# A change to a kernel

A Trainium2 kernel in raw Bass. Each change is traced through the code before it is run; then its result is given, and at the end why.

## The inputs

From the reference program:

~~~python
D_MODEL = 1024
BATCH = 1
SEQ = 1024
DEPTH = 1
HEAD_DIM = 64
MIX_WIDTH = D_MODEL
RWKV_WIDTH = 3 * D_MODEL // 8
LRU_WIDTH = D_MODEL // 4
SBA_WIDTH = MIX_WIDTH - RWKV_WIDTH - LRU_WIDTH
RWKV_HEADS = RWKV_WIDTH // HEAD_DIM
LRU_BLOCKS = LRU_WIDTH // HEAD_DIM
SBA_HEADS = SBA_WIDTH // HEAD_DIM
DECAY_RANK = 64
ICLR_RANK = 64
GATE_RANK = 128
RWKV_GN_EPS = 64e-5
CONV_WIDTH = 4
LRU_C = 8.0
SBA_BLOCK = 128
RWKV_COLS = 3 * RWKV_WIDTH + DECAY_RANK + ICLR_RANK + GATE_RANK
LRU_COLS = 2 * LRU_WIDTH
SBA_COLS = 3 * SBA_WIDTH
IN_COLS = RWKV_COLS + LRU_COLS + SBA_COLS
N_EXPERTS = 16
N_GROUPS = 4
EXPERTS_PER_GROUP = N_EXPERTS // N_GROUPS
TOP_K = 2
D_EXPERT = 512
MOE_BLOCK = 256
ALPHA = (2.0 * DEPTH) ** 0.25
BETA = (8.0 * DEPTH) ** -0.25
LN_EPS = 1e-5
RMS_EPS = 1e-6
kernel_name = 'hymba_rwkv7_rglru_stickbreak_grouped_moe'
~~~

The reference program's inputs, by name, type and shape:

~~~text
x: float32 [1, 1024, 1024]
w_in: float32 [1, 1024, 3072]
shift_mu: float32 [1, 1408]
rwkv_w0: float32 [1, 384]
rwkv_w_up: float32 [1, 64, 384]
rwkv_a0: float32 [1, 384]
rwkv_a_up: float32 [1, 64, 384]
rwkv_g_up: float32 [1, 128, 384]
rwkv_k_k: float32 [1, 384]
rwkv_k_a: float32 [1, 384]
rwkv_r_k: float32 [1, 384]
rwkv_ln_g: float32 [1, 384]
rwkv_ln_b: float32 [1, 384]
lru_conv_w: float32 [1, 4, 256]
lru_conv_b: float32 [1, 256]
lru_wa: float32 [1, 4, 64, 64]
lru_ba: float32 [1, 256]
lru_wx: float32 [1, 4, 64, 64]
lru_bx: float32 [1, 256]
lru_lambda: float32 [1, 256]
lru_norm_g: float32 [1, 256]
sba_norm_g: float32 [1, 384]
w_out: float32 [1, 1024, 1024]
ln1_g: float32 [1, 1024]
ln1_b: float32 [1, 1024]
ln2_g: float32 [1, 1024]
ln2_b: float32 [1, 1024]
router_w: float32 [1024, 16]
router_b: float32 [16]
exp_w_gate: float32 [1, 16, 1024, 512]
exp_w_up: float32 [1, 16, 1024, 512]
exp_w_down: float32 [1, 16, 512, 1024]
~~~

## The kernel

This version passes the check below. Parts that the changes do not touch are left out, as marked.

~~~python
import math
from contextlib import ExitStack
import concourse.bass as bass
from concourse import mybir
F32 = mybir.dt.float32
BF16 = mybir.dt.bfloat16
I32 = mybir.dt.int32
U32 = mybir.dt.uint32
U8 = mybir.dt.uint8
ALU = mybir.AluOpType
ACT = mybir.ActivationFunctionType
AX = mybir.AxisListType
D = 1024
S = 1024
P = 128
NT = S // P
KT = D // P
# ... lines 18 to 21 left out
RW_T, LRU_T, SBA_T = 11, 4, 6
RW_END = LRU_T + RW_T
CT = RW_T + LRU_T + SBA_T
V_COL = CT * P
IN_COLS = V_COL + SBA_W
HB = 512
# ... lines 28 to 33 left out
ROWS = S + P
NPE = E_N // 2
MAXR = 2 * S // C + NPE
def wait(e, sem, v):
    if v > 0:
        e.wait_ge(sem, v)
def layer_kernel(nc, t, out):
    ctx = ExitStack()
    with ctx:
# ... lines 43 to 54 left out
        restart = sb("restart", [P, S], BF16)
# ... lines 56 to 60 left out
        pc = sb("pc", [P, NPAIR, S // C])
        carry = sb("carry", [P, 2])
        RK = sb("RK", [P, RW_T + 6, S])
        RW = RK[:, 0:RW_T, :]
        KB = RK[:, RW_T:RW_T + 6, :]
        YT = sb("YT", [P, KT, S])
        SQ = sb("SQ", [P, 9, S])
        XS = sb("XS", [P, 12, S])
        TT = sb("TT", [P, 3, S])
# ... lines 70 to 77 left out
        V_CW, V_CB, V_BA, V_BX, V_LAM, V_LG = vcol(8), vcol(2), vcol(2), vcol(2), vcol(2), vcol(2)
        V_L1G, V_L1B = vcol(KT), vcol(KT)
        V_LAST = nvec[0]
        V_NMU, V_NKA = vcol(RW_T), vcol(3)
        V_C, V_NC, V_L1 = vcol(2), vcol(2), vcol(2)
        assert nvec[0] <= 96
        def v1(i):
            return vec[:, i:i + 1]
        PS = [ctx.enter_context(nc.psum_tensor(f"PS{i}", [P, 2 * HB], F32)) for i in range(4)]
        s_const = sem("consts_loaded")
        s_derived = sem("derived_consts_dve")
        s_lamc = sem("lambda_steps_act")
        s_masks = sem("masks_built_pool")
        s_masksd = sem("masks_built_dve")
        s_x = [sem(f"x_or_sums_loaded{i}") for i in range(NT)]
        s_w = [sem(f"w_in_loaded{i}") for i in range(4)]
        s_pp = sem("proj_in_psum")
        s_pa = sem("shift_kept_by_act")
        s_pd = sem("shift_done_by_dve")
        s_pe = sem("proj_copied_by_act")
        s_ts, s_ss = sem("x_sums_dve"), sem("weight_sums_pool")
        s_mp, s_me, s_md = sem("quarter_products_in_psum"), sem("quarters_copied_act"), sem("quarters_added_dve")
        s_ld, s_la, s_lp = sem("lru_dve"), sem("lru_act"), sem("lru_pe")
        s_rd, s_ra, s_rp = sem("rwkv_dve"), sem("rwkv_act"), sem("rwkv_pe")
        s_pq, s_pk, s_pz, s_pm = [sem(f"delta_{x}_in_psum") for x in ("products", "rows", "z", "level")]
        s_pt, s_pu, s_pw, s_pf = [sem(f"delta_{x}_in_psum") for x in ("inverse", "inverse_transposed", "wy", "fh")]
        s_pj, s_ps = [sem(f"delta_{x}_in_psum") for x in ("jg", "state")]
        s_px = sem("inverse_start_in_psum")
        s_ks = sem("keys_turned_pool")
        s_mk, s_tok, s_zc, s_m1 = [sem(f"delta_{x}") for x in ("products_masked", "rows_copied", "z_copied", "level_copied")]
        s_wy, s_hf, s_jg, s_st, s_so = [sem(f"delta_{x}") for x in ("wy_copied", "fh_added", "jg_copied", "state", "out")]
        s_mo, s_dec = sem("delta_rows_decayed"), sem("delta_decay_diagonals")
        s_wo, s_rc, s_op = sem("w_out_loaded"), sem("router_consts_loaded"), sem("mixed_in_psum")
        s_xr = [sem(f"x_rows_loaded{i}") for i in range(6)]
        s_n1d, s_n1a = sem("norm1_dve"), sem("norm1_act")
        s_x1p, s_x1t, s_lg = sem("residual_transposed"), sem("residualT_copied"), sem("raw_logits_in_psum")
        s_rtw, s_csp, s_csd = sem("router_weights_scaled"), sem("router_sums_in_psum"), sem("router_consts_dve")
        s_lgt, s_lgd = sem("logit_shift"), sem("logits_done")
        s_rpool, s_q, s_qd, s_qa, s_qp = [sem(f"router_{x}") for x in ("pool", "chain", "dve", "act", "pe")]
        s_tab = sem("block_table_ready")
        s_gh, s_gp, s_gates = sem("gate_one_hots"), sem("gates_in_psum"), sem("block_gates_ready")
        s_acc, s_put, s_gc = sem("sums_initialized"), sem("scatter_tokens_picked"), sem("block_gate_picked")
        s_hot, s_idp, s_idx, s_x1d = [sem(x) for x in ("dispatch_one_hots", "tokens_in_psum", "block_tokens", "x1_stored")]
        s_pick = sem("block_tokens_picked")
        s_third = [sem(f"weight_thirds_loaded{k}") for k in range(5)]
        s_xg, s_xgp, s_ta, s_td = sem("block_rows"), sem("block_transposed"), sem("xgT_act"), sem("xgT_dve")
        s_g1, s_u1, s_si, s_hd = sem("gate_in_psum"), sem("up_in_psum"), sem("silu_done"), sem("hidden_done")
        s_htp, s_htd, s_y1 = sem("hidden_transposed"), sem("hiddenT_copied"), sem("down_in_psum")
        s_hd2, s_htp2, s_hta = sem("hidden_done_2"), sem("hidden_transposed_2"), sem("hiddenT_copied_2_act")
        s_ya, s_yd, s_ys = sem("y_act"), sem("y_dve"), sem("y_stored")
        s_tick = [sem("sp_passed_wait"), sem("pool_passed_wait")]
        s_l2, s_n2a, s_out, s_scaled = sem("norm2_consts"), sem("norm2_act"), sem("out_stored"), sem("x1_scaled")
        s_f1, s_f2, s_f3, s_f4 = [sem(f"norm2_{x}") for x in ("moments_dve", "moments_act", "times_gain", "plus_bias")]
        s_init = sem("identities_set")
        s_tl, s_ul = sem("inverse_level"), sem("inverse_transposed_level")
        s_bz, s_bx, s_bv = sem("z_in_psum"), sem("attn_transposed"), sem("attn_v_in_psum")
        s_bc = sem("attn_carry_kept")
        s_bd, s_ba, s_bt, s_bo = sem("attn_dve"), sem("attn_act"), sem("attnT_copied"), sem("attn_out_copied")
        s_ns = sem("head_squares_act")
        s_na, s_np, s_nd = sem("head_norm_act"), sem("head_norm_pe"), sem("head_norm_dve")
        s_fm, s_fg, s_fq = [sem(f"rwkv_norm_{x}_in_psum") for x in ("means", "gates", "squares")]
        s_f1d, s_f2d, s_f3d, s_f4d = [sem(f"rwkv_norm_{x}") for x in ("centered", "scaled", "biased", "gated")]
        s_fa, s_fb, s_wo2 = sem("rwkv_norm_squared"), sem("rwkv_norm_root"), sem("w_out_late_loaded")
        const_loads = [(vec[:, 0:V_LAST], t["vecs"]), (w_up[:, :], t["lora_up"]), (g_up[:, :], t["g_up"]),
                       (lru_w[:, :, :, :], t["lru_w"])]
        CONSTS = 16 * len(const_loads)
        block = ctx.enter_context(nc.Block())
        def proj_sp(e):
            for ct in range(CT):
# ... lines 147 to 159 stand in the diff
        def weights_of(p):
            n = FIRST_PAIR + 2 * p
            a, b = [XS[:, 8 + (n + i) % 4, :] for i in range(2)]
            s1, s2, s4 = [WSUM[:, p % 2, i, :] for i in range(3)]
            return n, a[:, 0:HB], a[:, HB:S], b[:, 0:HB], b[:, HB:S], s1, s2, s4
        def pair_rows(p):
# ... lines 166 to 179 stand in the diff
                wait(e, s_w[(n + i) % 4], 16 * ((n + i) // 4 + 1))
            if p >= 2:
                wait(e, s_pp, n - 2)
            e.tensor_tensor(s1, b1, b2, ALU.add).then_inc(s_ss, 1)
            wait(e, s_ss, 4 * p + 1)
            e.tensor_tensor(s2, s1, a1, ALU.subtract).then_inc(s_ss, 1)
            wait(e, s_ss, 4 * p + 2)
# ... lines 187 to 193 stand in the diff
            def product(i, left, right):
# ... lines 195 to 221 stand in the diff
            A, B = pair_rows(p)
            wait(e, s_mp, 5 * p + 1)
            wait(e, s_pd, r)
            e.copy(A[:, 0:HB], quarter(p, 0)).then_inc(s_me, 1)
            after(n)
            after(n + 1)
            if r >= 0:
                wait(e, s_derived, 1)
                wait(e, s_md, 7 * (p + 1))
                for i, x in enumerate((A, B)):
                    e.activation(RW[:, r + i, :], x, ACT.Identity, scale=v1(V_NMU + r + i)).then_inc(s_pa, 1)
        def pair_dve(e, p, after):
            n, r = FIRST_PAIR + 2 * p, FIRST_PAIR + 2 * p - LRU_T
            A, B = pair_rows(p)
            d0 = 7 * p
            def add(to, i, other):
# ... lines 238 to 248 stand in the diff
            wait(e, s_mp, 5 * p + 5)
            wait(e, s_md, d0 + 3)
            add(B[:, HB:S], 4, B[:, 0:HB])
            add(A[:, HB:S], 4, A[:, HB:S])
            after(n + 1)
            wait(e, s_pp, n + 1)
            wait(e, s_md, d0 + 5)
            add(B[:, 0:HB], 5, B[:, 0:HB])
            wait(e, s_pp, n + 2)
            add(A[:, HB:S], 6, A[:, HB:S])
            if r >= 0:
                for i, x in enumerate((A, B)):
                    wait(e, s_pa, r + i + 1)
                    e.scalar_tensor_tensor(RW[:, r + i, 1:S], x[:, 0:S - 1], v1(V_MU + r + i), RW[:, r + i, 1:S],
                                           ALU.mult, ALU.add).then_inc(s_pd, 1)
        def pair_at(n):
            p = (n - FIRST_PAIR) // 2
            return p if (n - FIRST_PAIR) % 2 == 0 and 0 <= p < PAIRS else None
        def paired(n):
            return FIRST_PAIR <= n < FIRST_PAIR + 2 * PAIRS
        def proj_free(e, n):
            m = n - 2
            if paired(m):
                wait(e, s_md, 7 * PAIRS - 1)
# ... lines 273 to 279 stand in the diff
            if n < CT:
                wait(e, s_w[n % 4], 16 * (n // 4 + 1))
                for half in range(2):
                    if half and paired(n - 2):
                        wait(e, s_md, 7 * PAIRS)
                    for kt in range(KT):
                        if n == 0 and half == 0:
                            wait(e, s_x[kt], 16)
                        m = e.matmul(acc[:, half * HB:(half + 1) * HB], XS[:, 8 + n % 4, kt * P:(kt + 1) * P],
                                     XS[:, kt, half * HB:(half + 1) * HB], start=kt == 0, stop=kt == KT - 1)
            else:
                i = n - CT
                if i == 0:
                    for k in range(1, 4):
                        wait(e, s_w[k], 16 * (CT // 4 + 1))
                wv = XS[:, 9:12, :].rearrange("p a b -> p (a b)").rearrange("p (k c) -> p k c", k=KT)
                for kt in range(KT):
                    m = e.matmul(acc[:, 0:SBA_W], XS[:, kt, i * P:(i + 1) * P], wv[:, kt, :],
                                 start=kt == 0, stop=kt == KT - 1)
            m.then_inc(s_pp, 1)
        def proj_act(e, n):
            wait(e, s_pp, n + 1)
            if n < LRU_T:
                e.copy(YT[:, 3 + n, :], PS[n % 2][:, :]).then_inc(s_pe, 1)
            elif n < RW_END:
                r = n - LRU_T
                wait(e, s_derived, 1)
                e.activation(RW[:, r, :], PS[n % 2][:, :], ACT.Identity, scale=v1(V_NMU + r)).then_inc(s_pa, 1)
            elif n < RW_END + NPAIR:
                e.mul(SQ[:, n - RW_END, :], PS[n % 2][:, :], HD ** -0.5).then_inc(s_pe, 1)
            elif n < CT:
                e.copy(SQ[:, n - RW_END, :], PS[n % 2][:, :]).then_inc(s_pe, 1)
            else:
                e.copy(SV[:, n - CT, :], PS[n % 2][:, 0:SBA_W]).then_inc(s_pe, 1)
        def proj_dve(e, r):
            wait(e, s_pa, r + 1)
            e.scalar_tensor_tensor(RW[:, r, 1:S], PS[(r + LRU_T) % 2][:, 0:S - 1], v1(V_MU + r), RW[:, r, 1:S],
                                   ALU.mult, ALU.add).then_inc(s_pd, 1)
        LD, LA, LP = 14, 12, 3
        def exp_ln(e):
            e.preload_act_table_set("natural_log_exp_and_others")
        def lru_bufs(u):
            return KB[:, 3 * u, :], KB[:, 3 * u + 1, :], KB[:, 3 * u + 2, :], TT[:, u, :], YT[:, 3 + u, :], YT[:, 5 + u, :]
        def lru_dve(e, u):
            A, B, Cc, Dd, G, X = lru_bufs(u)
            n = [u * LD]
            def step(ins):
                ins.then_inc(s_ld, 1)
                n[0] += 1
# ... lines 329 to 336 stand in the diff
                own()
                step(e.scalar_tensor_tensor(A[:, back:S], X[:, 0:S - back], v1(V_CW + 2 * (3 - back) + u),
                                            A[:, back:S], ALU.mult, ALU.add))
            yield
            wait(e, s_la, u * LA + 1)
            own()
            step(e.tensor_scalar(B, B, 0.044715, 1.0, ALU.mult, ALU.add))
            own()
            step(e.tensor_tensor(B, B, G, ALU.mult))
            wait(e, s_la, u * LA + 2)
            own()
            step(e.scalar_tensor_tensor(G, B, 1.0, G, ALU.add, ALU.mult))
            wait(e, s_la, u * LA + 4)
            own()
            step(e.tensor_tensor(Dd, Dd, A, ALU.mult))
            yield
            wait(e, s_la, u * LA + 5)
            own()
            step(e.tensor_scalar_max(B, B, 2.0 ** -62))
            wait(e, s_la, u * LA + 8)
            own()
            step(e.tensor_tensor(A, X, A, ALU.subtract))
            wait(e, s_la, u * LA + 9)
            own()
            step(e.tensor_tensor(Dd, Dd, A, ALU.mult))
            own()
            step(e.tensor_tensor_scan(A, Cc, Dd, 0.0, ALU.mult, ALU.add))
            own()
            step(e.scalar_tensor_tensor(A, G, 0.5, A, ALU.mult, ALU.mult))
            yield
            wait(e, s_la, u * LA + 12)
            own()
            step(e.scalar_tensor_tensor(G, A, v1(V_LG + u), B, ALU.mult, ALU.mult))
# ... lines 370 to 377 stand in the diff
                wait(e, s_la, u * LA + 1)
                e.activation(B, B, ACT.Tanh, scale=0.7978845608028654).then_inc(s_la, 1)
                wait(e, s_lp, u * LP + 1)
                wait(e, s_la, u * LA + 2)
                e.activation(Cc, PS[2][:, :], ACT.Sigmoid, bias=v1(V_BA + u)).then_inc(s_la, 1)
                wait(e, s_lp, u * LP + 2)
                wait(e, s_la, u * LA + 3)
                e.activation(Dd, PS[3][:, :], ACT.Sigmoid, bias=v1(V_BX + u)).then_inc(s_la, 1)
                wait(e, s_ld, u * LD + 7)
                wait(e, s_masksd, 1)
                wait(e, s_la, u * LA + 4)
                e.activation(B, Cc, ACT.Tanh, scale=v1(V_C + u)).then_inc(s_la, 1)
                return
            if part == 2:
                wait(e, s_lp, u * LP + 3)
                wait(e, s_la, u * LA + 10)
                e.activation(B, PS[2][:, :], ACT.Ln, scale=1.0 / HD, bias=consts[:, 0:1]).then_inc(s_la, 1)
                wait(e, s_la, u * LA + 11)
                e.activation(B, B, ACT.Exp, scale=-0.5).then_inc(s_la, 1)
                return
            exp_ln(e)
            wait(e, s_la, u * LA + 5)
            e.activation(Cc, Cc, ACT.Exp, scale=v1(V_NC + u)).then_inc(s_la, 1)
            wait(e, s_ld, u * LD + 9)
            wait(e, s_la, u * LA + 6)
            e.activation(A, B, ACT.Ln, bias=1.0).then_inc(s_la, 1)
            wait(e, s_la, u * LA + 7)
            e.activation(X, B, ACT.Ln, scale=2.0).then_inc(s_la, 1)
            wait(e, s_ld, u * LD + 10)
            wait(e, s_la, u * LA + 8)
            e.activation(A, A, ACT.Exp, scale=0.5).then_inc(s_la, 1)
            wait(e, s_ld, u * LD + 13)
            wait(e, s_la, u * LA + 9)
            e.activation(B, A, ACT.Square).then_inc(s_la, 1)
        def heads_sum(e, acc, src):
            for half in range(2):
                m = e.matmul(acc[:, half * HB:(half + 1) * HB], head_ones[:, :], src[:, half * HB:(half + 1) * HB],
                             start=True, stop=True)
            return m
        def lru_pe(e, u, part):
            A, B = lru_bufs(u)[0:2]
            if part < 2:
                if part == 0:
                    wait(e, s_masksd, 1)
                    wait(e, s_const, CONSTS)
                    wait(e, s_ld, u * LD + 4)
                    wait(e, s_la, (u - 1) * LA + 11 if u else 0)
                for half in range(2):
                    for b in range(2):
                        q = slice(b * HD, (b + 1) * HD)
                        m = e.matmul(PS[2 + part][q, half * HB:(half + 1) * HB], lru_w[q, part, u, :],
                                     A[q, half * HB:(half + 1) * HB], start=True, stop=True)
                m.then_inc(s_lp, 1)
                return
            wait(e, s_la, u * LA + 10)
            heads_sum(e, PS[2], B).then_inc(s_lp, 1)
        RD, RA, RP = 14, 8, 4
        def rw_bufs(g):
            T = [TT[:, i, :] for i in range(3)] if g != 1 else [YT[:, 5 + i, :] for i in range(3)]
            return T + [KB[:, g, :], KB[:, 3 + g, :], YT[:, g, :], RW[:, g, :], RW[:, 3 + g, :], RW[:, 6 + g, :]]
        def rw_pre_act(e):
            wait(e, s_pd, RW_T)
            e.activation(RW[0:HD, 9, :], RW[0:HD, 9, :], ACT.Tanh)
            e.activation(RW[:, 10, :], RW[:, 10, :], ACT.Sigmoid).then_inc(s_ra, 1)
        def rw_act(e, g, part):
            T1, T2, T3, K, B, Y, r, k, v = rw_bufs(g)
            a0, d0, p0 = g * RA + 1, g * RD, g * RP
            if part == 0:
                if g == 0:
# ... lines 447 to 474 left out
        def rw_dve(e, g):
# ... lines 476 to 490 left out
            step(e.tensor_tensor(T1, T2, T1, ALU.subtract))
# ... lines 492 to 512 left out
            step(e.tensor_copy(pc[:, g, :], T3[:, C - 1:S:C]))
# ... lines 514 to 555 left out
        def masks_dve(e):
# ... lines 557 to 566 left out
            step(e.memset(restart[:, 0:S:C], 0.0))
# ... lines 568 to 575 left out
            step(e.tensor_tensor(dff, jf, ip, ALU.subtract))
# ... lines 577 to 623 left out
        Eb = [lay(S) for _ in range(2)]
        ATb = [lay(S) for _ in range(2)]
        assert off[0] <= 12 * S
# ... lines 627 to 636 left out
        def mats_pool(e):
            for b in range(NB):
                tk, _ = tile_of(b)
                wait(e, s_rd, RD * NPAIR)
                if b == 0:
                    wait(e, s_pp, CT + NT)
# ... lines 643 to 674 left out
        def in_quarters(e, acc, product):
            for g, h, n, c, r, q in QUARTERS:
                to, left, right = product(g, h, n, c, r, q)
# ... lines 678 to 894 left out
                for _ in range(PIECES[k] - (lead if k == 0 else 0)):
                    piece(e, j)
                    j += 1
                if b == NB - 1:
                    beside(e, k)
        ITEMS = [(half, g) for half in range(2) for g in range(NPAIR)]
        def item(j):
            half, g = ITEMS[j]
            t = slice(half * HB, (half + 1) * HB)
            return g, t, KB[:, g, t], YT[:, g, t], TT[:, 1, (j % 2) * HB:(j % 2 + 1) * HB], RB(j % 2), RB(2 + j % 2)
        def rnorm_means(e, j):
            g, t, O, Y, x, bank, squares = item(j)
            wait(e, s_so, 2 * NB)
            wait(e, s_hf, NB)
            wait(e, s_f4d, j - 1)
            e.matmul(bank, head_ones[:, :], O, start=True, stop=True).then_inc(s_fm, 1)
        def rnorm_gates(e, j):
            g, t, O, Y, x, bank, squares = item(j)
            wait(e, s_f1d, j + 1)
            e.matmul(bank, g_up[:, g * P:(g + 1) * P], RW[:, 10, t], start=True, stop=True).then_inc(s_fg, 1)
            wait(e, s_jg, NB)
            wait(e, s_fa, j + 1)
            wait(e, s_f2d, j - 1)
            e.matmul(squares, head_ones[:, :], x, start=True, stop=True).then_inc(s_fq, 1)
        def rnorm_square(e, j):
            g, t, O, Y, x, bank, squares = item(j)
            wait(e, s_f1d, j + 1)
            wait(e, s_f2d, j - 1)
            e.activation(x, O, ACT.Square).then_inc(s_fa, 1)
        def rnorm_root(e, j):
            g, t, O, Y, x, bank, squares = item(j)
            wait(e, s_fq, j + 1)
            e.activation(x, squares, ACT.Ln, scale=1.0 / HD, bias=consts[:, 2:3]).then_inc(s_fb, 1)
            wait(e, s_fb, 2 * j + 1)
            e.activation(x, x, ACT.Exp, scale=-0.5).then_inc(s_fb, 1)
        def rnorm_center(e, j):
            g, t, O, Y, x, bank, squares = item(j)
            wait(e, s_fm, j + 1)
            e.scalar_tensor_tensor(O, bank, -1.0 / HD, O, ALU.mult, ALU.add).then_inc(s_f1d, 1)
        def rnorm_finish(e, j):
            g, t, O, Y, x, bank, squares = item(j)
            wait(e, s_f1d, j + 1)
            wait(e, s_fb, 2 * (j + 1))
            e.scalar_tensor_tensor(O, O, v1(V_LNG + g), x, ALU.mult, ALU.mult).then_inc(s_f2d, 1)
            wait(e, s_f2d, j + 1)
            e.scalar_tensor_tensor(Y, O, v1(V_LNB + g), Y, ALU.add, ALU.add).then_inc(s_f3d, 1)
            wait(e, s_f3d, j + 1)
            wait(e, s_fg, j + 1)
            e.tensor_tensor(Y, Y, bank, ALU.mult).then_inc(s_f4d, 1)
        Rl = TT[:, 0, :]
        SPANS = []
        for n in range(NPAIR * NT):
            i = n % NT // 2 if n % 2 == 0 else NT - 1 - n % NT // 2
            kv = (i + 1) * P
            cuts = [(HB, kv), (0, HB)] if kv > HB else [(0, kv)]
            SPANS += [(n, n // NT, i, lo, hi, lo == cuts[0][0], lo == 0) for lo, hi in cuts]
        NU = len(SPANS)
        BD, BA = 3, 2
        two = lambda x: x.rearrange("p (h c) -> p h c", h=2)
        Z, R2 = two(PS[0][:, :]), two(Rl)
        E2, AT2 = [two(x) for x in Eb], [two(x) for x in ATb]
        BETA2 = two(TT[:, 1, :])
        carried = [sum(1 + (x[4] - x[3] == P) for x in SPANS[:u] if not x[6]) for u in range(NU + 1)]
        heads = [(hh, slice(hh * HD, (hh + 1) * HD)) for hh in range(2)]
        def sba_pe(e, j):
            step = j % KINDS
            u = j // KINDS - (2, 3, 2, 0, 2)[step]
            if not 0 <= u < NU:
                return
# ... lines 964 to 970 stand in the diff
                    ins = e.matmul(Z[:, hh, 0:w], SQ[h, g, i * P:(i + 1) * P], SQ[h, 3 + g, lo:hi],
                                   start=True, stop=True)
                ins.then_inc(s_bz, 1)
                return
            if step in (0, 2):
                hh = step // 2
                wait(e, s_bd, BD * (u + 1))
                wait(e, s_bt, 2 * u + hh)
                for k in range(len(tiles)):
                    ins = e.transpose(PS[1][:, k * P:(k + 1) * P], E2[u % 2][:, hh, k * P:(k + 1) * P], ident[:, :])
                ins.then_inc(s_bx, 1)
                return
            half = (len(tiles) + 1) // 2
            if step == 4:
                wait(e, s_bt, 2 * u + 2)
                if first:
                    wait(e, s_bo, n)
            for k in (range(half) if step == 4 else range(half, len(tiles))):
                for hh, h in heads:
                    ins = e.matmul(PS[1][h, HB + (i % 4) * P:HB + (i % 4 + 1) * P],
                                   SV[:, tiles[k], g * P + hh * HD:g * P + (hh + 1) * HD],
                                   AT2[u % 2][:, hh, k * P:(k + 1) * P], start=first and k == 0,
                                   stop=last and k == len(tiles) - 1)
            if (step == 1) == (len(tiles) > 1):
                ins.then_inc(s_bv, 1)
        def sba_turned(e, u, hh):
            if 0 <= u < NU:
                w = SPANS[u][4] - SPANS[u][3]
                wait(e, s_bx, 2 * u + hh + 1)
                wait(e, s_bv, u - 1)
                e.copy(AT2[u % 2][:, hh, 0:w], PS[1][:, 0:w]).then_inc(s_bt, 1)
        def sba_act(e, j):
            step = j % KINDS
            if step in (0, 2):
                sba_turned(e, j // KINDS - 2, step // 2)
            u = j // KINDS - (3 if step == 2 else 0)
            if not 0 <= u < NU or step < 2:
                return
            n, g, i, lo, hi, first, last = SPANS[u]
            w = hi - lo
            if step == 2 and last:
                wait(e, s_bv, u + 1)
                e.copy(YT[:, 5 + g, i * P:(i + 1) * P], PS[1][:, HB + (i % 4) * P:HB + (i % 4 + 1) * P])\
                 .then_inc(s_bo, 1)
            if step == 3:
                wait(e, s_bz, u + 1)
                if u == 0:
                    wait(e, s_pp, CT + NT)
                wait(e, s_bx, 2 * (u - 1) if u > 1 else 0)
                e.activation(E2[u % 2][:, :, 0:w], Z[:, :, 0:w], ACT.Sigmoid, scale=-1.0).then_inc(s_ba, 1)
            if step == 4:
                wait(e, s_bd, BD * u)
                e.activation(BETA2[:, :, 0:w], Z[:, :, 0:w], ACT.Sigmoid).then_inc(s_ba, 1)
        def sba_scan(e, u, hh):
            n, g, i, lo, hi, first, last = SPANS[u]
            w = hi - lo
            keep, R = E2[u % 2][:, hh, 0:w], R2[:, hh, 0:w]
            wait(e, s_bd, BD * u)
            wait(e, s_bc, carried[u])
            if first:
                e.memset(R[:, w - 1:w], 0.0)
            else:
                e.tensor_copy(R[:, w - 1:w], carry[:, hh:hh + 1])
            wait(e, s_ba, BA * u + 1)
            if first:
                e.tensor_tensor_scan(R[:, 0:w - 1][:, ::-1], keep[:, 1:w][:, ::-1], begin[:, HB - w + 1:HB][:, ::-1],
                                     0.0, ALU.mult, ALU.max).then_inc(s_bd, 1)
            else:
                e.tensor_tensor_scan(R[:, 0:w - 1][:, ::-1], keep[:, 1:w][:, ::-1], keep[:, 1:w][:, ::-1],
                                     carry[:, hh:hh + 1], ALU.mult, ALU.min).then_inc(s_bd, 1)
# ... lines 1041 to 1120 left out
        rt_w = small(KT * E_N)
        rt_b = small(E_N)
        rt_bias, rt_sums, rt_const = small(KT * E_N), small(2 * E_N), small(2 * E_N)
# ... lines 1124 to 1135 left out
        earlier, rank_of = small(G_E * G_E), small(2 * G_E)
# ... lines 1137 to 1185 left out
        def store_x1(e, i):
            wait(e, s_n1d, NORM_D * (i + 1))
            e.dma_start(x1d[i * P:(i + 1) * P, :], X1[:, i, :]).then_inc(s_x1d, 16)
            if i == 0:
                e.dma_start(x1d[S:ROWS, :], X1[:, i, :]).then_inc(s_x1d, 16)
        def mixed_sp(e):
            for k, kts in enumerate(((3, 4), (5, 6))):
                wait(e, s_bz, NU // NPAIR * (k + 1))
                for kt in kts:
                    e.dma_start(WO[kt], t["w_out"][kt]).then_inc(s_wo, 16)
            wait(e, s_bz, NU)
            wait(e, s_bv, NU)
            for kt in (7, 0, 1, 2):
                e.dma_start(WO[kt], t["w_out"][kt]).then_inc(s_wo2, 16)
# ... lines 1200 to 1221 left out
        def out_pe(e, i, halves=range(2), kts=OUT_KT):
            for half in halves:
                for kt in kts:
                    if i == 0 and half == 0 and kt == OUT_KT[0]:
# ... lines 1226 to 1228 left out
                    if i == 0 and half == 0 and kt == 5:
                        wait(e, s_nd, NPAIR - 1)
                    if i == 0 and half == 0 and kt == 7:
                        wait(e, s_nd, NPAIR)
                        wait(e, s_wo2, 16 * 4)
                    if i == 1 and half == 0 and kt == OUT_KT[0]:
                        wait(e, s_na, 2 * NPAIR)
                    if i >= 2 and half == 0 and kt == OUT_KT[0]:
                        wait(e, s_n1d, NORM_D * (i - 2) + 1)
                    if kt == 0:
                        wait(e, s_f4d, NPAIR if i < NT // 2 else 2 * NPAIR)
                    ins = e.matmul(PS[i % 2][:, half * HB:(half + 1) * HB], YT[:, kt, i * P:(i + 1) * P],
                                   WO[kt][:, half * HB:(half + 1) * HB], start=kt == OUT_KT[0], stop=kt == OUT_KT[-1])
# ... lines 1242 to 1358 left out
        def x1_transposes(e, i):
# ... lines 1360 to 1363 left out
            for kt in range(KT):
                ins = e.transpose(PS[2][:, kt * P:(kt + 1) * P], XR[i % 6][:, kt * P:(kt + 1) * P], ident[:, :])
# ... lines 1366 to 1368 left out
        def logits_pe(e, i):
# ... lines 1370 to 1372 left out
            for kt in range(KT):
                ins = e.matmul(raw_logits(i), X1T[:, kt * P:(kt + 1) * P], rt_w[:, kt * E_N:(kt + 1) * E_N],
                               start=kt == 0, stop=kt == KT - 1)
# ... lines 1376 to 1380 left out
        def router_weights_dve(e):
            by_kt = lambda x: x.rearrange("p (k e) -> p k e", e=E_N)
            wait(e, s_rc, 16 * 4)
            e.tensor_tensor(by_kt(rt_bias), by_kt(rt_w), over(vec[:, V_L1B:V_L1B + KT], E_N), ALU.mult).then_inc(s_rtw, 1)
            e.wait_ge(s_rtw, 1)
            e.tensor_tensor(by_kt(rt_w), by_kt(rt_w), over(vec[:, V_L1G:V_L1G + KT], E_N), ALU.mult).then_inc(s_rtw, 1)
# ... lines 1387 to 1430 left out
        assert roff[0] <= 3 * S
        def te(x):
            return x.rearrange("p (i e) -> p i e", e=E_N)
        def router_pool(e):
# ... lines 1435 to 1453 left out
            e.iota(row_trash, [[0, 1]], base=S + 1, channel_multiplier=1, allow_small_or_imprecise_dtypes=True)\
# ... lines 1455 to 1460 left out
        def router_dve(e):
# ... lines 1462 to 1470 left out
            TTo(te(lg), te(lg), over(c8[0], E_N), ALU.subtract).then_inc(s_qd, 1)
# ... lines 1472 to 1498 left out
            step(TTo(square(pm), square(k16), turned(k16), ALU.subtract))
# ... lines 1500 to 1532 left out
            step(TTo(r_sta, r_end, rounds, ALU.subtract))
# ... lines 1534 to 1564 left out
            step(TTo(gate_rest, both_gates, gate_bf[:, 0, :], ALU.subtract))
            step(e.tensor_copy(gate_bf[:, 1, :], gate_rest))
            step(TTo(gate_rest, gate_rest, gate_bf[:, 1, :], ALU.subtract))
# ... lines 1568 to 1643 left out
        def moe_sp(e):
# ... lines 1645 to 1676 left out
            for i in range(NT):
                e.dma_start(FIN[i], sums[i * P:(i + 1) * P, :]).then_inc(s_x[i], 16)
        def moe_pool(e):
            e.wait_ge(s_scaled, 1)
            e.dma_start(sums[S:ROWS, :], X1[:, 0, :]).then_inc(s_ys, 16)
# ... lines 1682 to 1703 left out
        def xg_transposes(e, half):
            for kt in range(half * KT // 2, (half + 1) * KT // 2):
                ins = e.transpose(PS[1][:, kt * P:(kt + 1) * P], Xg[:, kt * P:(kt + 1) * P], ident[:, :])
# ... lines 1707 to 1712 left out
        def moe_pe(e):
# ... lines 1714 to 1719 left out
            def body(i, pair):
# ... lines 1721 to 1725 left out
                for kt in range(KT):
                    ins = two_experts(e, PS[0][:, 0:HB], XgT[:, kt * P:(kt + 1) * P], n, kt * E_F, kt == 0, kt == KT - 1)
                ins.then_inc(s_g1, 1)
                e.wait_ge(s_third[(n + 1) % 5], third_loaded(n + 1))
                for kt in range(KT):
                    ins = two_experts(e, PS[0][:, HB:2 * HB], XgT[:, kt * P:(kt + 1) * P], n + 1, kt * E_F, kt == 0,
                                      kt == KT - 1)
# ... lines 1733 to 1809 left out
        def final_moments_dve(e, i):
            x, st, m = FIN[i], stats[:, i % 2, :], mv[:, i, :]
            wait(e, s_x[i], 32)
# ... lines 1813 to 1817 left out
        def final_moments_act(e, i):
            x, m, n = FIN[i], mv[:, i, :], i - BY_DVE
            wait(e, s_x[i], 32)
# ... lines 1821 to 1836 left out
        def final_apply(e, i):
            x, m = FIN[i], mv[:, i, :]
            wait(e, s_n2a, 2 * (i + 1))
            e.scalar_tensor_tensor(x, x, m[:, 0:1], LN2[0], ALU.subtract, ALU.mult).then_inc(s_f3, 1)
            wait(e, s_f3, i + 1)
            e.scalar_tensor_tensor(x, x, m[:, 2:3], LN2[1], ALU.mult, ALU.add).then_inc(s_f4, 1)
        def final_dve(e):
            e.wait_ge(s_l2, 32)
            for i in range(BY_DVE):
                final_moments_dve(e, i)
            for i in range(NT):
                final_apply(e, i)
        def final_act(e):
            for i in range(BY_DVE):
                final_root(e, i)
            for i in range(BY_DVE, NT):
                final_moments_act(e, i)
                final_root(e, i)
        def final_sp(e):
            for i in range(NT):
                wait(e, s_f4, i + 1)
                e.dma_start(out[0, i * P:(i + 1) * P, :], FIN[i]).then_inc(s_out, 16)
            e.wait_ge(s_out, 16 * NT)
        @block.sync
        def _(e):
            proj_sp(e)
            mixed_sp(e)
            moe_sp(e)
            final_sp(e)
        @block.gpsimd
        def _(e):
            masks_pool(e)
            for p in range(PAIRS):
                weight_sums(e, p)
            mats_pool(e)
            router_pool(e)
            moe_pool(e)
        LRU_AT = [LRU_T + 3 * u for u in range(2)]
        RW_AT = [RW_END + 2 * g for g in range(NPAIR)]
        PE_AFTER, ACT_AFTER, LRU_DVE_AFTER = {}, {RW_END - 1: [(rw_pre_act,)]}, {}
        for u, n in enumerate(LRU_AT):
            PE_AFTER[n] = [(lru_pe, u, 0), (lru_pe, u, 1)]
            PE_AFTER[n + 2] = [(lru_pe, u, 2)]
            for part in range(3):
                ACT_AFTER[n + part] = [(lru_act, u, part)]
                LRU_DVE_AFTER[n + part] = u
        for g, n in enumerate(RW_AT):
            for part in range(3):
                late = 2 if part == 2 and n + part >= CT else 0
                PE_AFTER.setdefault(n + part + late, []).append((rw_pe, g, part))
                ACT_AFTER.setdefault(n + part, []).append((rw_act, g, part))
        @block.scalar
        def _(e):
            lam_act(e)
            def after(n):
                for f, *args in ACT_AFTER.get(n, ()):
                    f(e, *args)
            for n in range(CT + NT):
                if pair_at(n) is not None:
                    pair_act(e, pair_at(n), after)
                elif not paired(n):
                    proj_act(e, n)
                    after(n)
            for b in range(NB):
                side_by_side(mats_act, sba_act, beside_act, e, b)
            after_delta_act(e)
            router_act(e)
            moe_act(e)
            exp_ln(e)
# ... lines 1906 to 1913 stand in the diff
                    next(lru[0])
                if n in LRU_DVE_AFTER:
                    next(lru[LRU_DVE_AFTER[n]], None)
                if n == LRU_AT[0] + 2:
                    next(lru[1])
            for p in range(PAIRS):
                pair_dve(e, p, after)
            for r in range(FIRST_PAIR + 2 * PAIRS - LRU_T, RW_T):
                proj_dve(e, r)
            for g in range(NPAIR):
                rw_dve(e, g)
            for b in range(NB):
                side_by_side(mats_dve, sba_dve, beside_dve, e, b, LEAD)
            after_delta_dve(e)
            router_dve(e)
            moe_dve(e)
            final_dve(e)
        @block.tensor
        def _(e):
            def after(n):
                for f, *args in PE_AFTER.get(n, ()):
                    f(e, *args)
            for n in range(CT + NT):
                if pair_at(n) is not None:
                    pair_pe(e, pair_at(n), after)
                elif not paired(n):
                    proj_pe(e, n)
                    after(n)
            for b in range(NB):
                side_by_side(mats_pe, sba_pe, beside_pe, e, b)
            after_delta_pe(e)
            router_pe(e)
            moe_pe(e)
def lay_out(inputs, np):
    f = {k: np.asarray(v) for k, v in inputs.items()}
    tiles = lambda a: a.reshape(-1, P).T
    vecs = [tiles(f[k]) for k in ("shift_mu", "rwkv_w0", "rwkv_a0", "rwkv_k_k", "rwkv_k_a", "rwkv_r_k", "rwkv_ln_g",
                                  "rwkv_ln_b", "sba_norm_g", "lru_conv_w", "lru_conv_b", "lru_ba", "lru_bx",
                                  "lru_lambda", "lru_norm_g", "ln1_g", "ln1_b")]
    w = f["w_in"][0].reshape(KT, P, IN_COLS)
    lru = np.stack([f[k][0].reshape(2, 2, HD, HD) for k in ("lru_wa", "lru_wx")])
    order = [*range(RW_T, RW_END), *range(RW_T), *range(RW_END, CT)]
    a = {
        "x": f["x"][0],
        "xT": f["x"][0].T.reshape(KT, P, S),
        "w_in": w[:, :, :V_COL].reshape(KT, P, CT, P).transpose(2, 1, 0, 3).reshape(CT, P, D)[order],
        "w_v": w[:, :, V_COL:].transpose(1, 0, 2).reshape(P, KT * SBA_W),
        "vecs": np.concatenate(vecs, axis=1),
        "lora_up": np.concatenate([f["rwkv_w_up"][0], f["rwkv_a_up"][0]], axis=0),
        "g_up": f["rwkv_g_up"][0],
        "lru_w": lru.transpose(2, 3, 0, 1, 4).reshape(P, 2, 2, HD),
        "w_out": f["w_out"][0].reshape(KT, P, D),
        "ln": np.stack([f[k][0] for k in ("ln1_g", "ln1_b", "ln2_g", "ln2_b")]),
        "router_w": f["router_w"].reshape(KT, P, E_N).transpose(1, 0, 2).reshape(P, KT * E_N),
        "router_b": f["router_b"].reshape(1, E_N),
        "w_gate": f["exp_w_gate"][0],
        "w_upx": f["exp_w_up"][0],
        "w_down": f["exp_w_down"][0],
    }
    return {k: np.ascontiguousarray(v) for k, v in a.items()}
def kernel(**inputs):
    import numpy as np
    import concourse.bacc as bacc
    from concourse.bass_utils import run_bass_kernel_spmd
    nc = bacc.Bacc("TRN2", target_bir_lowering=False, num_devices=1)
    arrays = {f"in_{k}": v for k, v in lay_out(inputs, np).items()}
    t = {k[3:]: nc.dram_tensor(k, v.shape, mybir.dt.from_np(v.dtype), kind="ExternalInput").ap()
         for k, v in arrays.items()}
    out = nc.dram_tensor("out", (1, S, D), F32, kind="ExternalOutput").ap()
# ... lines 1983 to 1985 left out
~~~

## The check

Each version is built for the chip and then run in the instruction-level simulator with its race detector on. The run must end, and the outputs must be finite and agree with the reference within bounds. A version can fail by a data race, a semaphore race, a deadlock, NaN or inf, wrong values, a read of memory that it has not written, or a refusal by the build. The simulator fills memory that was never written with NaN and refuses most reads of bytes that still belong to an earlier tile. The race detector takes semaphore waits and drains, with what follows from them, as order. Queue order serves between TensorE's matmuls and transposes, except in the row-tile case below; on another engine it does not order a compute instruction's write after an earlier compute instruction's read, whatever the distance. It also counts as data races, when nothing orders them, two engines on one PSUM bank and 32-partition quadrant, reads included; two matmuls from different row tiles of one tiling mode into one bank and quadrant; and two Pool instructions in which different Q7 cores both read or both write the same 16 partitions, the cores being counted from each operand's start partition. A wait on an engine's compute instruction covers its earlier compute instructions. Most reads of SBUF or PSUM bytes last written under another tensor's name are refused, padding included.

## Change 1, to the kernel above

~~~diff
--- before.py
+++ after.py
@@ -147,13 +147,13 @@
                 if ct >= 4:
                     wait(e, s_pp, ct - 3)
                 e.dma_start(XS[:, 8 + ct % 4, :], t["w_in"][ct]).then_inc(s_w[ct % 4], 16)
-                if ct == 0:
-                    for kt in range(KT):
+                if ct < 2:
+                    for kt in range(4 * ct, 4 * ct + 4):
                         e.dma_start(XS[:, kt, :], t["xT"][kt]).then_inc(s_x[kt], 16)
             for k in range(1, 4):
                 wait(e, s_pp, CT - 4 + k)
                 e.dma_start(XS[:, 8 + k, :], t["w_v"][:, (k - 1) * S:k * S]).then_inc(s_w[k], 16)
-        FIRST_PAIR, PAIRS, WHOLE = 2, 6, 2
+        FIRST_PAIR, PAIRS = 0, 7
         XSUM = [SQ[:, 2 * i:2 * i + 2, :].rearrange("p a b -> p (a b)").rearrange("p (k c) -> p k c", k=4) for i in range(4)]
         XQ = {(j, k): XS[:, 4 * j:4 * j + 4, k * HB:(k + 1) * HB] for j in range(2) for k in range(2)}
         WSUM = YT[:, 0:3, :].rearrange("p a b -> p (a b)").rearrange("p (s i c) -> p s i c", s=2, i=3)
@@ -166,14 +166,18 @@
             n = FIRST_PAIR + 2 * p
             return (YT[:, 3 + n, :], YT[:, 4 + n, :]) if n < LRU_T else (YT[:, 7, :], TT[:, 2, :])
         def x_sums(e):
-            for kt in range(KT):
-                wait(e, s_x[kt], 16)
-            e.tensor_tensor(XSUM[0], XQ[0, 1], XQ[0, 0], ALU.subtract).then_inc(s_ts, 1)
-            wait(e, s_ts, 1)
-            e.tensor_tensor(XSUM[1], XQ[1, 1], XSUM[0], ALU.subtract).then_inc(s_ts, 1)
-            e.tensor_tensor(XSUM[2], XQ[1, 1], XQ[0, 1], ALU.subtract).then_inc(s_ts, 1)
-            wait(e, s_ts, 2)
-            e.tensor_tensor(XSUM[3], XQ[1, 0], XSUM[1], ALU.subtract).then_inc(s_ts, 1)
+            for k in range(4):
+                wait(e, s_x[k], 16)
+                e.tensor_tensor(XSUM[0][:, k, :], XQ[0, 1][:, k, :], XQ[0, 0][:, k, :], ALU.subtract).then_inc(s_ts, 1)
+            for k in range(4):
+                wait(e, s_x[4 + k], 16)
+                wait(e, s_ts, 4 + k)
+                e.tensor_tensor(XSUM[1][:, k, :], XQ[1, 1][:, k, :], XSUM[0][:, k, :], ALU.subtract).then_inc(s_ts, 1)
+            for k in range(4):
+                e.tensor_tensor(XSUM[2][:, k, :], XQ[1, 1][:, k, :], XQ[0, 1][:, k, :], ALU.subtract).then_inc(s_ts, 1)
+            wait(e, s_ts, 8)
+            for k in range(4):
+                e.tensor_tensor(XSUM[3][:, k, :], XQ[1, 0][:, k, :], XSUM[1][:, k, :], ALU.subtract).then_inc(s_ts, 1)
         def weight_sums(e, p):
             n, a1, a2, b1, b2, s1, s2, s4 = weights_of(p)
             for i in range(2):
@@ -187,7 +191,7 @@
             e.tensor_tensor(b1, a1, b1, ALU.subtract).then_inc(s_ss, 1)
             e.tensor_tensor(s4, a2, s2, ALU.subtract).then_inc(s_ss, 1)
         def quarter(p, i):
-            q = 7 * p + i
+            q = 7 * p + i + 1
             return PS[q // 2 % 2][:, q % 2 * HB:(q % 2 + 1) * HB]
         def pair_pe(e, p, after):
             n, a1, a2, b1, b2, s1, s2, s4 = weights_of(p)
@@ -195,27 +199,33 @@
                 for k in range(4):
                     m = e.matmul(quarter(p, i), left[:, k * P:(k + 1) * P], right[:, k, :], start=k == 0, stop=k == 3)
                 return m
-            wait(e, s_pe, 1)
             wait(e, s_md, 7 * (p - 1) + 3)
-            for i in range(2):
-                wait(e, s_w[(n + i) % 4], 16 * ((n + i) // 4 + 1))
+            wait(e, s_w[n % 4], 16 * (n // 4 + 1))
+            if p == 0:
+                for k in range(4):
+                    wait(e, s_x[k], 16)
             product(0, a1, XQ[0, 0]).then_inc(s_mp, 1)
-            wait(e, s_ts, 4)
+            wait(e, s_md, 7 * (p - 1) + 5)
+            if p == 0:
+                for k in range(4, KT):
+                    wait(e, s_x[k], 16)
+            product(1, a2, XQ[1, 0]).then_inc(s_mp, 1)
+            after(n)
+            wait(e, s_w[(n + 1) % 4], 16 * ((n + 1) // 4 + 1))
+            wait(e, s_ts, 8)
             wait(e, s_ss, 4 * (p + 1))
-            wait(e, s_md, 7 * (p - 1) + 5)
-            product(1, s2, XSUM[1]).then_inc(s_mp, 1)
-            after(n)
-            wait(e, s_pe, 2)
             wait(e, s_md, 7 * (p - 1) + 6)
-            product(2, a2, XQ[1, 0]).then_inc(s_mp, 1)
+            product(2, s2, XSUM[1]).then_inc(s_mp, 1)
+            wait(e, s_ts, 12)
             wait(e, s_md, 7 * p)
             product(3, b1, XSUM[2]).then_inc(s_mp, 1)
             after(n + 1)
             wait(e, s_me, p + 1)
             product(4, s1, XSUM[0]).then_inc(s_mp, 1)
+            wait(e, s_ts, 16)
+            wait(e, s_md, 7 * p + 2)
+            product(5, b2, XSUM[3]).then_inc(s_pp, 1)
             wait(e, s_md, 7 * p + 1)
-            product(5, b2, XSUM[3]).then_inc(s_pp, 1)
-            wait(e, s_md, 7 * p + 2)
             product(6, s4, XQ[1, 1]).then_inc(s_pp, 1)
         def pair_act(e, p, after):
             n, r = FIRST_PAIR + 2 * p, FIRST_PAIR + 2 * p - LRU_T
@@ -238,11 +248,10 @@
                 e.tensor_tensor(to, quarter(p, i), other, ALU.add).then_inc(s_md, 1)
             after(n)
             wait(e, s_me, p + 1)
-            wait(e, s_mp, 5 * p + 2)
-            add(A[:, HB:S], 1, A[:, 0:HB])
             wait(e, s_mp, 5 * p + 3)
+            add(A[:, HB:S], 2, A[:, 0:HB])
             wait(e, s_md, d0 + 1)
-            add(A[:, 0:HB], 2, A[:, 0:HB])
+            add(A[:, 0:HB], 1, A[:, 0:HB])
             wait(e, s_mp, 5 * p + 4)
             wait(e, s_pd, r)
             add(B[:, 0:HB], 3, A[:, HB:S])
@@ -273,7 +282,7 @@
             elif LRU_T <= m < RW_END:
                 wait(e, s_pd, m - LRU_T + 1)
             elif m >= RW_END:
-                wait(e, s_pe, m - RW_END + WHOLE + 1)
+                wait(e, s_pe, m - RW_END + 1)
         def proj_pe(e, n):
             proj_free(e, n)
             acc = PS[n % 2]
@@ -329,8 +338,7 @@
                 return n[0]
             def own():
                 wait(e, s_ld, n[0])
-            wait(e, s_pe, WHOLE)
-            wait(e, s_md, 7)
+            wait(e, s_md, 14)
             own()
             step(e.tensor_scalar(A, X, v1(V_CW + 2 * 3 + u), v1(V_CB + u), ALU.mult, ALU.add))
             for back in range(1, 4):
@@ -370,8 +378,7 @@
         def lru_act(e, u, part):
             A, B, Cc, Dd, G, X = lru_bufs(u)
             if part == 0:
-                wait(e, s_pe, WHOLE)
-                wait(e, s_md, 7)
+                wait(e, s_md, 14)
                 wait(e, s_la, u * LA + 0)
                 e.activation(B, G, ACT.Square).then_inc(s_la, 1)
                 wait(e, s_ld, u * LD + 6)
@@ -964,7 +971,7 @@
             n, g, i, lo, hi, first, last = SPANS[u]
             tiles = range(lo // P, hi // P)
             if step == 3:
-                wait(e, s_pe, WHOLE + SBA_T + NT)
+                wait(e, s_pe, SBA_T + NT)
                 wait(e, s_ba, BA * u)
                 w = hi - lo
                 for hh, h in heads:
@@ -1906,8 +1913,8 @@
             final_act(e)
         @block.vector
         def _(e):
+            x_sums(e)
             masks_dve(e)
-            x_sums(e)
             lru = [lru_dve(e, u) for u in range(2)]
             def after(n):
                 if n == LRU_AT[0]:
~~~

### Trace

1. The hunks, in order.
- proj_sp: `xT` tiles 0-3 load after weight tile 0 and 4-7 after weight tile 1, on `s_x`. FIRST_PAIR goes 2→0, PAIRS 6→7, and WHOLE goes.
- x_sums: four large DVE ops become sixteen of [P, 512]; `s_ts` ends at 16, not 4.
- quarter: the index gains 1, so PS[0]/PS[1] banks shift.
- pair_pe: products 1 and 2 swap; waits on `s_w`, `s_x`, `s_ts`, `s_md` move; the `s_pe` waits go.
- pair_dve: reads quarter 2, then quarter 1.
- proj_free and sba_pe: `s_pe` thresholds lose WHOLE.
- lru_dve, lru_act: `s_md` 14 replaces `s_pe` 2 and `s_md` 7.
- vector block: x_sums now precedes masks_dve.

2. Loads. For ct=0 the loop gives kt 0..3, for ct=1 it gives 4..7; each `s_x[kt]` gets one 16. `if ct >= 4` means none of these issues waits. All eight tiles arrive once, under the same name XS. The old `if n == 0 and half == 0` wait in proj_pe is now dead, since n=0 is paired. Its replacement is in pair_pe at p=0: `s_x[0..3]` before product 0 and `s_x[4..7]` before product 1, which covers every later PE read of XQ.

3. x_sums. XSUM[0] pieces raise `s_ts` to 1..4, each behind `s_x[k]`. XSUM[1] piece k waits `s_x[4 + k]` and `s_ts` 4+k, already issued by then, so no self-block; XSUM[0][:, k] was done at k+1. XSUM[2] reads only XS: 9..12. XSUM[3] waits 8, then gives 13..16. Does PE read early? Product 2 (XSUM[1]) follows `wait(e, s_ts, 8)`, product 3 (XSUM[2]) follows 12, product 4 (XSUM[0]) is covered, product 5 (XSUM[3]) follows 16. Both inputs start at partition 0, so the Trainium skill's VectorE quadrant hazard does not arise. The slices `[:, k, :]` are the form that product already used.

4. PSUM slots. A quarter is 512 fp32, one 2 KiB bank, four in rotation. For p=0, q=1..7: PS0 high, PS1 low, PS1 high, PS0 low, PS0 high, PS1 low, PS1 high. The earlier tenant of q is q-4. DVE add order for one pair: quarter 2 (+1), 1 (+2), 3 (+3), 4 twice (+4, +5), 5 (+6), 6 (+7).
- Product 0 replaces (p-1, 3): `s_md` 7(p-1)+3.
- Product 1 replaces (p-1, 4): +5, after both reads.
- Product 2 replaces (p-1, 5): +6.
- Product 3 replaces (p-1, 6): 7p.
- Product 4 replaces (p, 0), read by ACT: `s_me` p+1.
- Product 5 replaces (p, 1): 7p+2.
- Product 6 replaces (p, 2): 7p+1, already passed.
The Trainium skill's PSUM page says any two engines on one bank and quadrant collide; each tenant's reader is finished before the next writer, and ACT reads only quarter 0, which DVE never reads.

5. Product counts. PE raises `s_mp` in order 0..4, so product 2 is 5p+3. DVE waits 5p+3, adds quarter 2 into A high, waits d0+1, adds quarter 1 into A low. Product 2 is now s2·XSUM[1] and product 1 is a2·XQ[1, 0], so the swap of operands and the swap of adds agree. The d0+1 wait orders the write of A low behind the read of A low. Does 7p+2 at product 5 lock against DVE? Past the hook, add 2 needs only `s_mp` 5p+3, `s_me` and DVE's own first add, all earlier. No cycle.

6. End of the pairs. p=6: q=43..49, so quarters 5 and 6 sit in PS0 low and high, quarters 3 and 4 in PS1. Tile 14 uses PS[0]: proj_free waits `s_md` 48 (quarter 5 read) and half 1 waits 49 (quarter 6 read). Tile 15 uses PS[1], with the same thresholds. Tile 16 has m=14 and waits `s_pd` 11: five pairs with r>=0 give 10, proj_dve(10) gives the eleventh. Its range starts at 0+14-4 = 10, so r=10 only.

7. `s_pp` and weight slots. Pair p yields counts 2p+1 and 2p+2, matching n+1 and n+2. Slot 0 reload at ct=4 waits `s_pp` 1, product 5 of pair 0. Are a1, a2 finished there? Products 0 and 1 precede it on TensorE, and Pool's reads end by `s_ss` 4(p+1), waited before product 2. ct=5 waits 2, after b2. WSUM slot p%2 is rewritten after `s_pp` n-2 = 2p-2, exactly the last count of pair p-2. PE's b weights are awaited before s2. The in-place b1 write touches nothing that products 0 and 1 read, so running them before the Pool sums is safe.

8. LRU inputs. Tiles 0..3 land in YT[:, 3..6] through pair_rows: p=0 rows 3,4; p=1 rows 5,6. lru_bufs takes G=YT[:, 3+u], X=YT[:, 5+u]. All four are complete at `s_md` 14, and ACT's copies into A are behind DVE's `s_me` waits. On DVE after(4) runs at the top of p=2, when 14 adds have been issued; no later add is needed. WSUM is YT rows 0..2, so no overlap.

9. Deadlock around the hooks at p=2. PE issues products 0 and 1, then lru_pe waiting `s_ld` 4. DVE reaches it without any p=2 product. ACT copies quarter 0 on `s_mp` 11, then runs lru_act part 0. ACT's part 1 waits `s_ld` 9, which DVE issues in after(5), behind `s_mp` 15; PE gets there since `s_me` 3 is already raised. At p=3 PE waits `s_la` 10, which ACT reaches. At p=0, DVE's first add waits for masks_dve to finish, but nothing printed in that chain needs a product.

10. `s_pe`. Tiles 0 and 1 no longer increment it. Tile 15 makes it 1 and V tiles bring 6+8=14. proj_free for n=17 waits 15-15+1=1; sba_pe waits 14. A leftover literal wait would be in lines left out; every printed one is adjusted.

11. Moving x_sums before masks_dve. Could mask scratch lie in SQ, so that it overwrites XSUM? The scratch definitions are among the lines left out. The printed evidence is that no wait separated masks_dve's last operations from x_sums' first SQ write inside x_sums, where only `s_x` stood. x_sums itself waits only on loads that nothing blocks and on its own earlier `s_ts` counts, so the move cannot lock. SQ is later overwritten by ACT only after `s_pp` 16, past all XSUM reads.

12. Weighing. Bank rotation, counts, operands and hook order all close. The riskiest new access is product 5 overwriting quarter 1's bank after the reordered adds; `wait(e, s_md, 7 * p + 2)` closes it. The residue is the unseen mask scratch. Winograd on four more tiles adds only fp32 rounding. The forecast is a pass.

Verdict before the run: it passes the check (chance of passing: 84 in 100).

### Result

The version passed the check. It also gave the right result on a Trainium2 chip.

## Why change 1 passed

A near version failed with a data race:

~~~text
PsumBankConflict: PSUM bank conflict (core 0): DVE READ(PS0) and the earlier PE WRITE(PS0) both use PSUM bank 0, partitions 0-31, and nothing orders them: the earlier instruction is PE instruction #224 and engine DVE is only synchronized with PE instructions through #216.
Prior Instruction I-4693 :  PE Matmult out=[dt.float32@PS0_set:[[1024, 128], [1, 512]]] in=[dt.float32@XS_set+7168:[[12288, 128], [1, 512]], dt.float32@XS_set+11136:[[12288, 128], [1, 128]]] start_tensor_calc=False stop_tensor_calc=True tile_size=(128, 128) tile_position=(0, 0) 
[cut]
~~~

From that version to this one:

~~~diff
--- before.py
+++ after.py
@@ -192,5 +192,5 @@
             e.tensor_tensor(s4, a2, s2, ALU.subtract).then_inc(s_ss, 1)
         def quarter(p, i):
-            q = 7 * p + i
+            q = 7 * p + i + 1
             return PS[q // 2 % 2][:, q % 2 * HB:(q % 2 + 1) * HB]
         def pair_pe(e, p, after):
~~~

The weakest place is the hand-over from the last pair to tile 14. `proj_free` lets tile 14 start on PS[0] at `s_md` 48 (`7 * PAIRS - 1`), and only its second half waits 49. That holds only if the last add, of quarter 6, reads a bank that half 0 does not write.

With `q = 7 * p + i + 1` and p=6, quarter 5 is q=48, PS[0] low, and quarter 6 is q=49, PS[0] high. Half 0 follows the 48th add and half 1 the 49th.

Without the `+ 1`, quarter 6 is q=48, PS[0] low: bank 0. Tile 14's half 0 then writes that bank while the 49th add may still read it. The message fits: `XS_set+7168` is XS tile 7, low half, and `XS_set+11136` is slot 10 at column 896. Those are the operands of tile 14's kt=7 matmul, and also of the last matmul of product 1 in pairs 1, 3 and 5; the count tells them apart. Seven pairs of 28 matmuls plus 20 LRU matmuls make 216, and eight more make 224. The DVE read is likely quarter 6's add, synchronized by `s_pp` 14.

The kernel before the change had six pairs, so quarter 6 was q=41, already PS[0] high. The rule, two engines on one bank and quadrant need an order, is in the message and the Trainium skill's PSUM page.

The trace in hindsight. Step 6 decided it: "quarters 5 and 6 sit in PS0 low and high", matched to `s_md` 48 and 49. That is the line the near version breaks.

Step 12 is false in "Winograd on four more tiles": the pairs covered tiles 2 to 13 and now cover 0 to 13, so two more. Step 12 also ranks product 5's bank as riskiest; the near version failed at step 6's place instead.

Step 11 (mask scratch against XSUM) and the masks_dve remark in step 9 rested on left-out lines; the pass settles both for the simulator, and the chip run gave the right result.

To carry over. When a change alters how many rotating PSUM quarters precede a fixed-bank user, recompute which banks the last quarters occupy and match each to the wait before the half that overwrites it; waits between pairs do not reveal a shifted rotation.
